# A change to a kernel

A Trainium2 kernel in Tile for eight cores. Each change is traced through the code before it is run; then its result is given, and at the end why.

## The inputs

From the reference program:

~~~python
D_MODEL = 1024
BATCH = 1
SEQ = 512
DEPTH = 2
GRID_W = 64
CTX_LEN = 256
N_MIXERS = 2
N_RET_LAYERS = (DEPTH + 1) // 2
N_CONV_LAYERS = DEPTH // 2
RET_HEADS = 4
RET_QK_DIM = D_MODEL // RET_HEADS
RET_V_DIM = 2 * RET_QK_DIM
RET_QK_TOTAL = RET_HEADS * RET_QK_DIM
RET_V_TOTAL = RET_HEADS * RET_V_DIM
RET_IN_DIM = 2 * RET_QK_TOTAL + 2 * RET_V_TOTAL
RET_CHUNK = 128
ROPE_AXES = (64, 96, 96)
ROPE_THETA = 10000.0
CONV_WIDTH = 31
N_EXPERTS = 64
TOP_K = 8
N_GROUPS = 8
TOPK_GROUPS = 4
EXPERT_DIM = 256
SHARED_DIM = 256
ROUTE_SCALE = 2.5
MOE_BLOCK = 128
NORM_EPS = 1e-6
LN_EPS = 1e-5
kernel_name = 'hybrid_retention_conformer_moe_dit'
_drawn_inputs = setup_float32
def setup_float32(seed: int = 0) -> dict:
    key = jax.random.key(0)
    ks = jax.random.split(key, 32)
    def nrm(k, shape, scale):
        return jax.random.normal(k, shape, jnp.float32) * scale
    D = D_MODEL
    p = 1.0 - 2.0 ** (-5.0 - np.arange(RET_HEADS))
    decay_base = jnp.asarray(np.log(p / (1.0 - p)), jnp.float32)
    return {
        'x': nrm(ks[0], (BATCH, SEQ, D), 1.0),
        'c': nrm(ks[1], (BATCH, D), 1.0),
        'ctx': nrm(ks[2], (BATCH, CTX_LEN, D), 1.0),
        'c_ctx': nrm(ks[3], (D,), 1.0),
        'mod_w': nrm(ks[4], (DEPTH, D, 6 * D), 0.5 * D ** -0.5),
        'mod_b': nrm(ks[5], (DEPTH, 6 * D), 0.02),
        'norms': 1.0 + nrm(ks[6], (DEPTH, 4, D), 0.05),
        'ret_w_in': nrm(ks[7], (N_RET_LAYERS, D, RET_IN_DIM), D ** -0.5),
        'ret_w_out': nrm(ks[8], (N_RET_LAYERS, RET_V_TOTAL, D), RET_V_TOTAL ** -0.5),
        'ret_decay': decay_base[None, None, :] + nrm(ks[9], (N_RET_LAYERS, 2, RET_HEADS), 0.1),
        'conv_w1': nrm(ks[10], (N_CONV_LAYERS, D, 2 * D), D ** -0.5),
        'conv_b1': nrm(ks[11], (N_CONV_LAYERS, 2 * D), 0.02),
        'conv_dw': nrm(ks[12], (N_CONV_LAYERS, CONV_WIDTH, D), CONV_WIDTH ** -0.5),
        'conv_b_dw': nrm(ks[13], (N_CONV_LAYERS, D), 0.02),
        'conv_ln_g': 1.0 + nrm(ks[14], (N_CONV_LAYERS, D), 0.05),
        'conv_ln_b': nrm(ks[15], (N_CONV_LAYERS, D), 0.02),
        'conv_w2': nrm(ks[16], (N_CONV_LAYERS, D, D), D ** -0.5),
        'conv_b2': nrm(ks[17], (N_CONV_LAYERS, D), 0.02),
        'moe_router': nrm(ks[18], (DEPTH, D, N_EXPERTS), D ** -0.5),
        'moe_bias': nrm(ks[19], (DEPTH, N_EXPERTS), 0.01),
        'moe_w1': nrm(ks[20], (DEPTH, N_EXPERTS, D, EXPERT_DIM), D ** -0.5),
        'moe_w3': nrm(ks[21], (DEPTH, N_EXPERTS, D, EXPERT_DIM), D ** -0.5),
        'moe_w2': nrm(ks[22], (DEPTH, N_EXPERTS, EXPERT_DIM, D), EXPERT_DIM ** -0.5),
        'shared_w1': nrm(ks[23], (DEPTH, D, SHARED_DIM), D ** -0.5),
        'shared_w3': nrm(ks[24], (DEPTH, D, SHARED_DIM), D ** -0.5),
        'shared_w2': nrm(ks[25], (DEPTH, SHARED_DIM, D), SHARED_DIM ** -0.5),
    }
def setup_float32(seed=0):
    import zlib
    import numpy as np
    out = dict(_drawn_inputs(seed))
    spreads = {}
    factors = {'conv_b1': 3.302, 'conv_ln_b': 3.652, 'conv_b2': 2.819}
    for name, (base, spread) in spreads.items():
        noise = np.random.default_rng([zlib.crc32(name.encode()), seed]).standard_normal(out[name].shape)
        drawn = base * np.exp(spread * noise) if base else spread * noise
        out[name] = __import__('jax').numpy.asarray(drawn.astype(out[name].dtype))
    for name, factor in factors.items():
        out[name] = (out[name] * factor).astype(out[name].dtype)
    return out
def setup_inputs():
    return {k: jnp.asarray(v).astype(jnp.bfloat16) for k, v in setup_float32(0).items()}
~~~

## The kernel

This version passes the check below. Parts that the changes do not touch are left out, as marked.

~~~python
import contextlib
import numpy as np
import concourse.bass as bass
import concourse.tile as tile
from concourse import mybir
BF = mybir.dt.bfloat16
F16 = mybir.dt.float16
F32 = mybir.dt.float32
I32 = mybir.dt.int32
U32 = mybir.dt.uint32
ALU = mybir.AluOpType
ACT = mybir.ActivationFunctionType
AX = mybir.AxisListType
RG = [list(range(8))]
EIGHT = ("core_a", "core_b", "hbm")
# ... lines 16 to 21 stand in the diff
        "ctx": (None, EIGHT, None),
        "c": (None, EIGHT),
        "c_ctx": (EIGHT,),
        "mod_w": (None, EIGHT, None),
        "ret_decay": (None, None, ("core_a", "core_b")),
        "ret_w_out": (None, EIGHT, None),
        "conv_dw": (None, None, EIGHT),
        "conv_b_dw": (None, EIGHT),
    }
def _rope_table():
    theta, axes, grid_w, t, l = 10000.0, (64, 96, 96), 64, 512, 256
    tok = np.arange(t)
    pos_lat = np.stack([np.full(t, l), tok // grid_w, tok % grid_w], -1).astype(np.float32)
    pos_ctx = np.stack([np.arange(l), np.zeros(l), np.zeros(l)], -1).astype(np.float32)
    pos = np.concatenate([pos_lat, pos_ctx], 0)
    parts = []
    for a, d in enumerate(axes):
        inv = np.float32(theta) ** (-np.arange(0, d, 2, dtype=np.float32) / np.float32(d))
        parts.append(pos[:, a : a + 1] * inv[None, :].astype(np.float32))
    ang = np.concatenate(parts, -1).astype(np.float32)
    return np.stack([np.cos(ang).T, np.sin(ang).T], 1).astype(np.float16)
def bc(ap, axis, n):
    t = ap.unsqueeze(axis)
    shape = list(t.shape)
    shape[axis] = n
    return t.to_broadcast(shape)
def kernel(tc, ins, outs):
    nc = tc.nc
    V, S, G, T, SY = nc.vector, nc.scalar, nc.gpsimd, nc.tensor, nc.sync
    out = outs[0]
    ins = {k: v[tuple(slice(None) for _ in v.shape)] for k, v in ins.items()}
    t_rope = nc.inline_tensor(np.ascontiguousarray(_rope_table()), name="rope_tab")
    t_pid = nc.inline_tensor(np.stack([np.arange(8), 8 * np.arange(8)], 1).astype(np.float32), name="pid_tab")
    t_tri = nc.inline_tensor((np.arange(64)[:, None] < np.arange(64)[None, :]).astype(np.float16), name="tri_tab")
    pair = (np.arange(8)[:, None] // 2 == np.arange(8)[None, :] // 2).astype(np.float32)
    t_hd = nc.inline_tensor(np.ascontiguousarray(pair[:, ::2]), name="head_tab")
    EN = mybir.EngineType
    st = contextlib.ExitStack()
    with st:
        st.enter_context(tc.manual_schedule(engines={EN.SP, EN.PE, EN.Pool, EN.Activation}))
        cst = st.enter_context(tc.tile_pool(name="cst", bufs=1))
# ... lines 63 to 66 left out
        psB = st.enter_context(tc.tile_pool(name="psB", bufs=3, space=bass.MemoryType.PSUM))
        dram = st.enter_context(tc.tile_pool(name="dram", bufs=2, space=bass.MemoryType.DRAM))
        def pa(shape=(128, 512), dt=F32):
            return psA.tile(list(shape), dt, tag="a", name="pa")
        def pb(shape=(128, 512), dt=F32):
            return psB.tile(list(shape), dt, tag="b", name="pb")
        def tt(o, a, b, op, eng=None):
            (eng or V).tensor_tensor(o, a, b, op)
        def exchange(*groups, behind=None):
            outs_ = [o for g in groups for o, _, _, _ in g]
            with tc.collective(replica_groups=RG, shared_outs=outs_, sems=len(groups)) as cc:
                incs = []
                for sem, g in zip(cc.sems, groups):
                    incs.append(
# ... lines 81 to 84 left out
                for sem, g, inc in zip(cc.sems, groups, incs):
                    cc.wait_inc(sem, inc, acquire=[o for o, _, _, _ in g])
# ... lines 87 to 96 left out
        def load(o, i):
# ... lines 98 to 103 left out
            paced.append(d)
        def free(o, i, eng=None):
            (eng or SY).dma_start(out=o, in_=i)
        def warm(n):
            ps = pa()
            for _ in range(n):
                T.matmul(ps[:], idh[:], zt[:, 0:512], start=True, stop=True)
        def table(name):
            S.preload_act_table_set(name)
        SILU, LNEXP = "silu_and_others", "natural_log_exp_and_others"
# ... lines 114 to 116 left out
        ep = early.enter_context(tc.tile_pool(name="early", bufs=1))
        table(LNEXP)
# ... lines 119 to 122 left out
        S.dma_start(out=cs[:, 0:1], in_=ins["c"].rearrange("a p -> p a"))
        S.dma_start(out=cs[:, 1:2], in_=ins["c_ctx"].unsqueeze(1))
# ... lines 125 to 127 left out
        G.memset(idf[:], 1.0)
        G.affine_select(idf[:], idf[:], [[1, 128]], ALU.is_equal, 0.0, base=0, channel_multiplier=-1)
        pid = SY.partition_id()
        pidg = G.partition_id()
# ... lines 132 to 148 left out
        S.dma_start(out=htab[:], in_=t_hd[:])
        trit = cst.tile([64, 64], F16, name="trit")
        S.dma_start(out=trit[:], in_=t_tri[:])
        def expert_parts(l, e, w, pid=pid):
            w1 = w[:, 0:2048].rearrange("p (k f) -> p k f", k=8)
            w3 = w[:, 2048:4096].rearrange("p (k f) -> p k f", k=8)
            w2 = w[:, 4096:6144].rearrange("p (c d) -> p c d", c=2)
            parts = []
            for t, nm, n in ((w1, "moe_w1", 8), (w3, "moe_w3", 8), (w2, "moe_w2", 2)):
                v = ins[nm][l].rearrange("e (k p) f -> e p k f", p=128)[bass.ds(pid * 8 + e, 1)]
                parts.append((t, v.rearrange("a p k f -> p (a k) f")))
# ... lines 160 to 165 left out
        def load_indirect(idx, w, which=(0, 1, 2)):
            for i in which:
                nm, k = (("moe_w1", 8), ("moe_w3", 8), ("moe_w2", 2))[i]
                G.indirect_dma_start(
                    w[:, i * 2048 : (i + 1) * 2048], None,
                    ins[nm].rearrange("l e (p k) f -> (l e p) (k f)", k=k),
# ... lines 172 to 192 left out
        G.memset(zt[:], 0.0)
# ... lines 194 to 203 left out
        eps6 = cst.tile([128, 1], F32, name="eps6")
        V.memset(eps6[:], 1e-6)
# ... lines 206 to 208 left out
        idh = cst.tile([128, 128], F16, name="idh")
        id_op = V.tensor_copy(idh[:], idf[:])
# ... lines 211 to 214 left out
        iota0 = cst.tile([128, 1], F32, name="iota0")
        onec = cst.tile([64, 1], F16, name="onec")
        V.memset(onec[:], 1.0)
        ones128 = cst.tile([128, 512], F16, name="ones128")
        V.memset(ones128[:], 1.0)
        ones64 = ones128[0:64, :]
        TW, CW = 896, 640
        Tt = ep.tile([128, TW], F32, name="Tt", tag="Tt")
        Ct = ep.tile([128, CW], F32, name="Ct")
        r0 = Tt
        r1 = ep.tile([128, TW], F32, name="r1")
        c0 = Ct
        c1 = ep.tile([128, CW], F32, name="c1")
        G.iota(r0[:], [[1, TW]], base=-384, channel_multiplier=-1, allow_small_or_imprecise_dtypes=True)
        G.iota(c0[:], [[1, CW]], base=128, channel_multiplier=-1, allow_small_or_imprecise_dtypes=True)
        iota1 = cst.tile([128, 1], F32, name="iota1")
        G.iota(iota1[:], [[0, 1]], base=1, channel_multiplier=1, allow_small_or_imprecise_dtypes=True)
        G.iota(iota0[:], [[0, 1]], base=0, channel_multiplier=1, allow_small_or_imprecise_dtypes=True)
        ejm = cst.tile([64, 8], F32, name="ejm")
        G.iota(ejm[:], [[-1, 8]], base=0, channel_multiplier=1, allow_small_or_imprecise_dtypes=True)
        e128 = cst.tile([64, 1], F32, name="e128")
        G.iota(e128[:], [[0, 1]], base=0, channel_multiplier=128, allow_small_or_imprecise_dtypes=True)
        sq = ep.tile([96, 1024], BF, name="sq", tag="xn")
        ssx = ep.tile([96, 1], F32, name="ssx")
        ssy = ep.tile([96, 1], F32, name="ssy")
        S.activation(sq[:, 576:1024], xt[:, 576:1024], ACT.Square, scale=1.0 / 32, accum_out=ssy[:])
# ... lines 241 to 267 stand in the diff
        mr1 = cst.tile([128, 8, 32], F32, name="mr1")
        xall = [ep.tile([128, 8, 4, 96], F16, name="xall%d" % i, tag="late%d" % i) for i in range(2)]
        exchange(
            [(mr1[:], ms1[:], "repeat", "R p f -> S p R f"), (xall[0][:], xnT[:, 0:4], "repeat", "R p k t -> S p R k t")],
            [(xall[1][:], xnT[:, 4:8], "repeat", "R p k t -> S p R k t")],
        )
        after(xnT[0:1, 7, 0:2])
        SY.dma_start(out=rope[:], in_=t_rope[:])
        SY.dma_start(out=wq, in_=win[:, :, bass.ds(hoff, 256)])
        SY.dma_start(out=wv[:], in_=win[:, :, bass.ds(pid * 256 + 2048, 256)])
        SY.dma_start(out=wg[:], in_=win[:, :, bass.ds(pid * 256 + 4096, 256)])
        after(xall[0][0:1, 0, 0, 0:2])
# ... lines 280 to 294 left out
        mtp = pa([128, 160], BF)
# ... lines 296 to 301 left out
        tp2 = pa([128, 8, 64], BF)
# ... lines 303 to 306 left out
        lg = cst.tile([128, 2], F32, name="lg")
        ab = cst.tile([128, 2], F32, name="ab")
        decf = cst.tile([128, 2], F32, name="decf")
        dec_op = V.tensor_copy(decf[:], dec[:])
        order(dec_op, xT_op)
        V.tensor_scalar(ab[:], decf[:], -1.0, None, ALU.mult)
        tt(ab[:], ab[:], decf[:], ALU.max)
        S.activation(ab[:], ab[:], ACT.Exp, scale=-1.0)
        S.activation(ab[:], ab[:], ACT.Ln, bias=1.0)
        V.tensor_scalar(lg[:], decf[:], 0.0, None, ALU.min)
        tt(lg[:], lg[:], ab[:], ALU.subtract)
        r1_op = V.tensor_scalar(r1[:], r0[:], -1.0, 0.0, ALU.mult, ALU.max)
        order(r1_op, xT_op)
# ... lines 320 to 332 stand in the diff
        A0 = cst.tile([128, 8, 2], F32, name="A0")
        V.scalar_tensor_tensor(A0[:], m0[:, 1, :, :], 1.0, bc(norm[:, 0, 0, :], 2, 2), ALU.add, ALU.mult)
# ... lines 335 to 347 stand in the diff
        kO = ep.tile([128, 768], F16, name="kO")
        qE = ep.tile([128, 512], F16, name="qE")
        qO = ep.tile([128, 512], F16, name="qO")
        def rope_proj(w, src, n, off, oE, oO, scale):
            raw = []
            for hf in range(2):
                ps = pa([128, n])
                for k in range(8):
                    T.matmul(
                        ps[:], w[:, k, :].rearrange("p (q two) -> p two q", two=2)[:, hf, :], src[:, k, :],
# ... lines 358 to 360 left out
                S.activation(r[:], ps[:], ACT.Copy, scale=scale)
                raw.append(r)
            co = rope[:, 0, off : off + n]
            si = rope[:, 1, off : off + n]
            a = ep.tile([128, n], F16, name="ra", tag="ra", bufs=2)
            b = ep.tile([128, n], F16, name="rb", tag="rb", bufs=2)
            tt(a[:], raw[0][:], co, ALU.mult)
            tt(b[:], raw[1][:], si, ALU.mult)
            tt(oE, a[:], b[:], ALU.subtract)
            a2 = ep.tile([128, n], F16, name="ra2", tag="ra", bufs=2)
            b2_ = ep.tile([128, n], F16, name="rb2", tag="rb", bufs=2)
            tt(a2[:], raw[0][:], si, ALU.mult)
            tt(b2_[:], raw[1][:], co, ALU.mult)
            tt(oO, a2[:], b2_[:], ALU.add)
# ... lines 375 to 380 stand in the diff
        vt = ep.tile([128, 6, 256], F16, name="vt", tag="late0")
        for j in range(6):
            ps = pa([128, 256])
            for k in range(8):
                lhs = u[:, k, j * 128 : (j + 1) * 128] if j < 4 else uc[:, k, (j - 4) * 128 : (j - 3) * 128]
                T.matmul(ps[:], lhs, wv[:, k, :], start=(k == 0), stop=(k == 7))
            S.copy(vt[:, j, :], ps[:])
        pT = ep.tile([128, 6, 512], F16, name="pT", tag="late1")
        for j in range(6):
            ps = pa()
            T.matmul(ps[:], kE[:, j * 128 : (j + 1) * 128], qE[:], start=True, stop=False)
            T.matmul(ps[:], kO[:, j * 128 : (j + 1) * 128], qO[:], start=False, stop=True)
# ... lines 393 to 396 left out
            tt(pT[:, j, :], ps[:], m, ALU.mult)
        sg = ep.tile([128, 2, 512], F16, name="sg", tag="sg")
        for c in range(2):
            ps = pa()
            for k in range(8):
                T.matmul(ps[:], wg[:, k, c * 128 : (c + 1) * 128], u[:, k, :], start=(k == 0), stop=(k == 7))
            S.activation(sg[:, c, :], ps[:], ACT.Silu)
# ... lines 404 to 406 left out
        ss = pb([1, 512])
# ... lines 408 to 416 left out
        for c in range(2):
            ps = pb()
            for j in range(6):
                T.matmul(ps[:], vt[:, j, c * 128 : (c + 1) * 128], pT[:, j, :], start=(j == 0), stop=(j == 5))
            tt(
                gt[:, c, :].rearrange("p (j s t) -> p s j t", s=8, j=4), ps[:].rearrange("p (s j t) -> p s j t", s=8, j=4),
# ... lines 423 to 425 left out
            S.activation(sqo[:], ps[:], ACT.Square)
            sqs.append(sqo)
        ys = ep.tile([128, 2, 4, 512], F16, name="ys", tag="u")
        rvh = [wbig.tile([64, 8, 512], F16, name="rvh0", tag="C"), ep.tile([64, 8, 512], F16, name="rvh1", tag="wqk")]
        for f in range(2):
            op = [pa() for _ in range(4)]
# ... lines 432 to 436 left out
            if f == 0:
                S.copy(sss[:], ss[:])
            for j in range(4):
                (V.tensor_copy if j % 2 else S.copy)(ys[:, f, j, :], op[j][:])
        table(LNEXP)
        mp2 = pb([128, 48])
# ... lines 443 to 453 left out
        hps = pa([64, 4])
        T.matmul(hps[:], sr[:], htab[:], start=True, stop=True)
        hs = ep.tile([64, 4], F32, name="hs")
        S.activation(hs[:], hps[:], ACT.Ln, bias=eps6[0:64, :])
        S.activation(hs[:], hs[:], ACT.Exp, scale=-0.5)
        hd = ep.tile([64, 4, 64], F16, name="hd")
        gn_op = V.tensor_tensor(hd[:], bc(idh[0:64, 0:64], 1, 4), bc(hs[:], 2, 64), ALU.mult)
        warm(4)
        yps = pb([128, 8, 64])
# ... lines 463 to 480 left out
        wk2 = st.enter_context(tc.tile_pool(name="wk2", bufs=1, reuse_waits="tile"))
        mp = st.enter_context(tc.tile_pool(name="mp", bufs=1, reuse_waits="tile"))
        sh0 = mp.tile([128, 6144], BF, name="sh0", tag="sh0")
        shared0 = load_shared(0, sh0)
        consts = {}
        def moe_prep(l):
            wr, mb = routers[l]
            shb = wk2.tile([128, 8, 64], F32, name="shb", tag="shb")
            V.tensor_copy(shb[:], bc(md[:, l * 6 + 3, :], 2, 64))
            shh = wk2.tile([128, 8, 64], F16, name="shh", tag="shh")
            V.tensor_copy(shh[:], shb[:])
            wrf = cst.tile([128, 8, 64], F32, name="wrf%d" % l, tag="wrf")
            S.copy(wrf[:], wr[:])
            wra = cst.tile([128, 8, 64], F32, name="wra%d" % l, tag="wra")
            tt(wra[:], wrf[:], bc(vecs[:, l * 3 + 1, :], 2, 64), ALU.mult)
# ... lines 496 to 500 left out
        def moe_consts(l):
            shb, shh, wrf, _, _, cE, shr = consts[l]
            ce = pa([64, 64])
            for k in range(8):
                T.matmul(ce[:], shb[:, k, :], wrf[:, k, :], start=(k == 0), stop=(k == 7))
            for g in range(2):
                sp = pa()
                for k in range(4):
                    T.matmul(sp[0:64, k * 128 : (k + 1) * 128], shh[:, g * 4 + k, :], idh[:], start=True, stop=True)
                S.copy(shr[:, g * 512 : g * 512 + 512], sp[0:64, :])
            S.copy(cE[:], ce[:])
        def rms64(s, eps=1e-6):
            ps = pa([128, 64])
            for k in range(8):
                T.matmul(ps[:], onesD[:], s[:, k, :], start=(k == 0), stop=(k == 7))
            r = wk2.tile([128, 64], F32, name="rstd", tag="rstd", bufs=2)
            S.activation(r[:], ps[:], ACT.Ln, bias=(eps6 if eps < 5e-6 else eps5)[:])
            S.activation(r[:], r[:], ACT.Exp, scale=-0.5)
            return r
        def square(y):
            s = wk2.tile([128, 8, 64], BF, name="rsq", tag="rsq")
            S.activation(s[:], y, ACT.Square)
            return s
        def residual(y, hold, A, mid=None, wr=0):
            s = square(y)
            warm(2)
            ya = wk2.tile([128, 8, 64], F32, name="rya", tag="rya", bufs=2)
            tt(ya[:], y, bc(A, 2, 64), ALU.mult)
            r = rms64(s)
            hn = res.tile([128, 8, 64], F32, name="h", tag="h")
            tt(ya[:], ya[:], bc(r[:], 1, 8), ALU.mult)
# ... lines 532 to 536 left out
        def scaled(hh, A):
            ha = wk2.tile([128, 8, 64], F32, name="pha", tag="rya", bufs=2)
            tt(ha[:], hh[:], bc(A, 2, 64), ALU.mult)
            return ha
        def modulated(ha, r, sh, eng=None):
            t = wk2.tile([128, 8, 64], F32, name="mt", tag="mt")
            tt(t[:], ha[:], bc(r[:], 1, 8), ALU.mult, eng)
            ub = wk2.tile([128, 8, 64], F16, name="ub", tag="ub")
            tt(ub[:], t[:], bc(sh, 2, 64), ALU.add, eng)
            return ub
        def emit(hh):
            hb_ = wk2.tile([128, 8, 64], BF, name="hb_", tag="ub")
            V.tensor_copy(hb_[:, 0:4], hh[:, 0:4])
            V.tensor_copy(hb_[:, 4:8], hh[:, 4:8])
            ob = mp.tile([64, 1024], BF, name="ob", tag="sh0")
            oall = [mp.tile([64, 8, 512], BF, name="oall%d" % g, tag=("rvo", "big")[g]) for g in range(2)]
            of = out[0].rearrange("(r t) f -> t r f", r=8)
            for g in range(2):
                ps = pa([64, 4, 128], BF)
                for k in range(4):
                    T.transpose(ps[:, k, :], hb_[:, g * 4 + k, :], idb[:])
                (S.copy if g else V.tensor_copy)(ob[:, g * 512 : g * 512 + 512], ps[:].rearrange("t k p -> t (k p)"))
# ... lines 559 to 561 left out
        def finish(y, hold, A):
            s = square(y)
            warm(2)
            ya = wk2.tile([128, 8, 64], F32, name="rya", tag="rya", bufs=2)
            tt(ya[:], y, bc(A, 2, 64), ALU.mult)
            r = rms64(s)
            warm(6)
            hb_ = wk2.tile([128, 8, 64], BF, name="hb_", tag="ub")
            ob = mp.tile([64, 1024], BF, name="ob", tag="sh0")
            oa = [mp.tile([64, 2, 8, 256], BF, name="oall%d" % g, tag=("rvo", "big")[g]) for g in range(2)]
            oall = [oa[g // 2][:, g % 2] for g in range(4)]
            of = out[0].rearrange("(r t) f -> t r f", r=8)
            for g in range(4):
                k2, f2 = slice(2 * g, 2 * g + 2), slice(256 * g, 256 * g + 256)
                y_op = V.tensor_tensor(ya[:, k2], ya[:, k2], bc(r[:], 1, 2), ALU.mult)
# ... lines 577 to 579 left out
                ps = pa([64, 2, 128], BF)
                for k in range(2):
                    T.transpose(ps[:, k, :], hb_[:, g * 2 + k, :], idb[:])
                S.copy(ob[:, f2], ps[:].rearrange("t k p -> t (k p)"))
# ... lines 584 to 586 left out
        def debug(l_sh, A):
            ha = scaled(h, A)
            r = rms64(square(h[:]))
            t = wk2.tile([128, 8, 64], F32, name="mt", tag="mt")
            tt(t[:], ha[:], bc(r[:], 1, 8), ALU.mult)
            tt(t[:], t[:], bc(l_sh, 2, 64), ALU.add)
            emit(t)
        def r7():
            return mp.tile([128, 6144], BF, name="r7", tag="rvo")
        def x15():
            return mp.tile([128, 6144], BF, name="x15", tag="sh0")
        def wide(tag):
            return wbig.tile([128, 6144], BF, name="wide" + tag, tag=tag)
        moe_prep(0)
        h = residual(yps[:], h, vecs[:, 0, :], lambda: moe_consts(0))
        if STOP == "u0":
            return debug(md[:, 3, :], vecs[:, 1, :])
# ... lines 604 to 615 stand in the diff
            SY.dma_start(out=rows[0:31, :], in_=ins["conv_dw"][0])
            SY.dma_start(out=rows[31:39, :], in_=ins["conv_ln_g"][0].rearrange("(r p) -> r p", p=128))
            SY.dma_start(out=rows[39:47, :], in_=ins["conv_ln_b"][0].rearrange("(r p) -> r p", p=128))
            SY.dma_start(out=rows[47:55, :], in_=ins["conv_b2"][0].rearrange("(r p) -> r p", p=128))
            cb = cst.tile([128, 3], BF, name="cb")
            b1 = ins["conv_b1"][0].unsqueeze(1)
            SY.dma_start(out=cb[:, 0:1], in_=b1[bass.ds(pid * 128, 128), :])
            SY.dma_start(out=cb[:, 1:2], in_=b1[bass.ds(pid * 128 + 1024, 128), :])
            SY.dma_start(out=cb[:, 2:3], in_=ins["conv_b_dw"].rearrange("a p -> p a"))
            return rows, cb
# ... lines 626 to 634 left out
        def behind(e):
            if e < 6:
                if e == 4:
                    late["e0"] = expert_parts(1, 0, we(), pidg)
                return free(*late["e0"][1][e - 4], G)
            q = e - 2
            G.dma_start(out=mw[q], in_=ins["mod_w"][q // 3, :, (q % 3) * 2048 : (q % 3 + 1) * 2048])
        def load_cw1(w, cw1):
            c1_ = kp(ins["conv_w1"][0])
            for g in (1, 0):
                free(cw1[:, g], c1_[:, :, bass.ds(pidg * 128 + 1024 * g, 128)], G)
            free(w[:, 2:4], cw2_rows(0, 2), G)
        def load_cw2(wc):
# ... lines 648 to 650 left out
            _, e0 = expert_parts(1, 0, late["e0"][0])
            free(*e0[2])
            return w
        def prep1(rows, cb):
            rtp = pa([128, 56], BF)
# ... lines 656 to 661 left out
            diag = mp.tile([128, PT, 128], BF, name="diag", tag="sh0")
# ... lines 663 to 667 left out
        def moe(l, hh, shared, experts):
            _, _, _, wra, mb5, cE, shr = consts[l]
            acc = accs[l]
            s = square(hh[:])
            lgq = pa([64, 64])
            for k in range(8):
                T.matmul(lgq[:], hh[:, k, :], wra[:, k, :], start=(k == 0), stop=(k == 7))
            lgp = pa([64, 72])
            for k in range(8):
                T.matmul(lgp[:, 64:65], s[:, k, :], onesD[:, 0:1], start=(k == 0), stop=(k == 7))
            rt_ = wk2.tile([64, 1], F32, name="rt_", tag="rt_")
            S.activation(rt_[:], lgp[:, 64:65], ACT.Ln, bias=eps6[0:64, :])
            S.activation(rt_[:], rt_[:], ACT.Exp, scale=-0.5)
            ha = scaled(hh, vecs[:, l * 3 + 1, :])
            sc = wk2.tile([64, 64], F32, name="sc", tag="sc")
            V.scalar_tensor_tensor(sc[:], lgq[:], rt_[:, 0:1], cE[:], ALU.mult, ALU.add)
            S.activation(sc[:], sc[:], ACT.Exp, scale=-1.0)
            S.activation(sc[:], sc[:], ACT.Ln, bias=1.0)
            S.activation(sc[:], sc[:], ACT.Exp, scale=-1.0)
            ud = uds[l]
            uts, utbs = [], []
            for g in range(2):
                hp_ = pa()
                for k in range(4):
                    T.transpose(hp_[0:64, k * 128 : (k + 1) * 128], ha[:, g * 4 + k, :], idf[:])
                utb = wk2.tile([64, 512], F16, name="utb", tag="utb%d" % g)
                S.activation(utb[:], hp_[0:64, :], ACT.Copy, scale=rt_[:, 0:1])
                utbs.append(utb)
                uts.append(wk2.tile([64, 512], F16, name="ut", tag="ut%d" % g))
            tt(uts[0][:], utbs[0][:], shr[:, 0:512], ALU.add, G)
            r = rms64(s)
            table(SILU)
            warm(4)
            bi = wk2.tile([64, 8, 8], F32, name="bi", tag="bi")
            tt(bi[:].rearrange("p a b -> p (a b)"), sc[:], mb5[:], ALU.add)
            g8 = wk2.tile([64, 8, 8], F32, name="g8", tag="g8")
            for g in range(8):
                V.max(g8[:, g, :], bi[:, g, :])
            gs = wk2.tile([64, 8], F32, name="gs", tag="gs")
            tt(gs[:], g8[:, :, 0], g8[:, :, 1], ALU.add)
            gm = wk2.tile([64, 8], F32, name="gm", tag="gm")
            V.max(gm[:], gs[:])
            gp = wk2.tile([64, 8], F32, name="gp", tag="gp")
            V.tensor_scalar(gp[:], gs[:], gm[:, 3:4], 1.0, ALU.is_ge, ALU.subtract)
            mk = wk2.tile([64, 8, 8], F32, name="mk", tag="mk")
            V.scalar_tensor_tensor(mk[:], bc(gp[:], 2, 8), 1e30, bi[:], ALU.mult, ALU.add)
            m8 = wk2.tile([64, 8], F32, name="m8", tag="m8")
            V.max(m8[:], mk[:].rearrange("p a b -> p (a b)"))
            mkh = wk2.tile([64, 64], F16, name="mkh", tag="mkh")
            V.tensor_scalar(mkh[:], mk[:].rearrange("p a b -> p (a b)"), m8[:, 7:8], None, ALU.is_ge)
            wT = pa([64, 64], F16)
            T.transpose(wT[:], mkh[:], idh[0:64, 0:64])
            warm(11)
            wTs = wk2.tile([64, 64], F16, name="wTs", tag="wTs")
            V.tensor_copy(wTs[:], wT[:])
            ws = wk2.tile([64, 64], F32, name="ws", tag="ws")
            sm = wk2.tile([64, 1], F32, name="sm", tag="sm")
            V.scalar_tensor_tensor(ws[:], mk[:].rearrange("p a b -> p (a b)"), m8[:, 7:8], sc[:], ALU.is_ge, ALU.mult, accum_out=sm[:])
            V.reciprocal(sm[:], sm[:])
            wsh = wk2.tile([64, 64], F16, name="wsh", tag="wsh")
            V.tensor_scalar(wsh[:], ws[:], sm[:, 0:1], 2.5, ALU.mult, ALU.mult)
            sel = wk2.tile([64, 512], F16, name="sel", tag="sel")
            with tc.collective(replica_groups=RG, shared_outs=[ud[:], sel[:]], sems=3) as cc:
# ... lines 731 to 733 left out
                tt(uts[1][:], utbs[1][:], shr[:, 512:1024], ALU.add, G)
# ... lines 735 to 737 left out
                if l == 0:
                    zero_acc(0, (1,), lambda t, v: free(t, v, G))
                else:
                    free(*expert_parts(1, 4, experts[4], pidg)[1][2], G)
                cc.wait_inc(cc.sems[1], i1, acquire=[sel[:]])
                cc.wait_inc(cc.sems[0], i0, acquire=[ud[:]])
                cc.wait_inc(cc.sems[2], i2, acquire=[ud[:]])
            exps = dict(experts)
            after(sel[0:1, 0:2])
            exps[5], e5 = expert_parts(l, 5, x15() if l else wide("A"))
            e4 = expert_parts(l, 4, exps[4])[1]
            free(*(e4[1] if l else e5[0]))
            incl = wk2.tile([64, 512], F16, name="incl", tag="incl")
            V.tensor_tensor_scan(incl[:], ones64, sel[:], 0.0, ALU.mult, ALU.add)
            ub = modulated(ha, r, md[:, l * 6 + 3, :], G)
# ... lines 753 to 817 stand in the diff
            sm2 = wk2.tile([64, 4], F32, name="sm2", tag="sm2")
# ... lines 819 to 827 stand in the diff
                sp_ = pa([128, 2])
                T.matmul(sp_[0:64, 0:1], trit[:], b2h[:], start=True, stop=True)
                T.matmul(sp_[0:1, 1:2], b2h[:], onec[:], start=True, stop=True)
                V.tensor_copy(stc, sp_[0:64, 0:1])
                nov = wk2.tile([1, 1], I32, name="nov", tag="nov")
                V.tensor_copy(nov[:], sp_[0:1, 1:2])
                return nov
            def spare(j):
                d = blkt("spd", [64, 2], F32, 2)
                V.scalar_tensor_tensor(d[:, 0:1], pidc[:, 0:1], 8.0 * j, stc, ALU.add, ALU.subtract)
                tt(d[:, 1:2], d[:, 0:1], b2c, ALU.is_lt)
# ... lines 839 to 845 stand in the diff
                bp = pa([128, 66])
                T.matmul(bp[:, 0:2], ssel[:], rc[:], start=True, stop=True)
                T.matmul(bp[:, 2:66], ssel[:], idh[0:64, 0:64], start=True, stop=True)
                srow = mp.tile([128, 64], F16, name="srow", tag="srow%d" % (j > 0))
                V.tensor_copy(srow[:], bp[:, 2:66])
                io = blkt("io", [128, 1], F32, 2)
# ... lines 852 to 862 stand in the diff
            load(*e5[1])
            load(*e5[2])
            exps[6] = load_expert(l, 6, wide("B"), load)
            exps[7] = load_expert(l, 7, r7(), load)
            s1, s3, s2 = shared
            sp = pa([128, 4, 64])
            for i, wsh in enumerate((s1, s3)):
                for c in range(2):
                    for k in range(8):
                        T.matmul(sp[:, i * 2 + c, :], wsh[:, k, c * 128 : c * 128 + 128], ub[:, k, :], start=(k == 0), stop=(k == 7))
            ssil = wk2.tile([128, 2, 64], F32, name="ssil", tag="ssil")
            S.activation(ssil[:], sp[:, 0:2, :], ACT.Silu)
            shT = wk2.tile([128, 2, 64], F16, name="shT", tag="shT")
# ... lines 876 to 882 stand in the diff
                    T.matmul(yo[:, k, :], s2[:, c, k * 128 : (k + 1) * 128], shT[:, c, :], start=(k == 0 and c == 0), stop=False)
            hTs = []
            def second(e):
                y = gemm2(exps[e], hTs[e], slot_w(disp[e]))
                if e == 6 and l == 0:
                    late["l1"] = load_layer1a()
                scatter(y, disp[e][1])
# ... lines 890 to 907 stand in the diff
                    late["w"] = conv_bufs()
                if e in (2, 3, 4):
# ... lines 910 to 916 stand in the diff
                second(8)
# ... lines 918 to 924 stand in the diff
                            load_indirect(o[3], wov)
                            od = d_idx(*o[0:3])
                            ohT = gemm1(wov, xpose(od[0], True), True)
                            scatter(gemm2(wov, ohT, slot_w(od)), od[1])
                over[0] = False
                table(LNEXP)
                if l == 0:
                    late["prep"] = prep1(*late["l1"])
                inc = cc.remote_dma_broadcast_einops(
                    rv[:], acc[0:512, :], remote_sem=cc.sems[0], rearrange="R (S t) f -> S t R f"
# ... lines 935 to 942 left out
            for k in range(8):
                for r_ in range(8):
                    T.matmul(
                        yo[:, k, :], rv[:, r_, k * 128 : (k + 1) * 128], idh[0:64, 0:64],
# ... lines 947 to 952 left out
        wc, cw1 = late["w"]
        rt, cbf, diag = late["prep"]
        upad = mp.tile([128, 542], F16, name="upad")
        G.memset(upad[:, 0:15], 0.0)
        G.memset(upad[:, 527:542], 0.0)
# ... lines 958 to 960 left out
        ub = wk2.tile([128, 8, 64], F16, name="ub", tag="ub")
        for g in range(2):
            k4 = slice(4 * g, 4 * g + 4)
            t_op = V.tensor_tensor(ha[:, k4], ha[:, k4], bc(r[:], 1, 4), ALU.mult)
            if g:
                order(t_op, u_op)
            u_op = V.tensor_tensor(ub[:, k4], ha[:, k4], bc(md[:, 6, k4], 2, 64), ALU.add)
        ua = mp.tile([128, 2, 8, 4, 64], F16, name="ua", tag="rvo")
        cw2 = late["cw2"]
        experts1 = {0: late["e0"][0]}
        def behind_ua():
            routers.append(load_router(1, G))
            free(cw2[:, 4:6], cw2_rows(6, 8), G)
            experts1[1], e1 = expert_parts(1, 1, we(), pidg)
            free(*e1[0], G)
# ... lines 976 to 980 left out
        table(SILU)
        warm(9)
        za = pa()
        zg = pa()
# ... lines 985 to 994 left out
        cw2 = [wc[:, 2, :], wc[:, 3, :]] + [cw2[:, i, :] for i in range(6)]
        cf = mp.tile([128, 3, 512], F32, name="cf", tag="big")
        mp3 = pa([128, 32])
        mods(mp3, 48, 80, 48)
        ms3 = wk2.tile([128, 32], F32, name="ms3", tag="ms3")
        mr3 = wk2.tile([128, 8, 32], F32, name="mr3", tag="mr3")
        th = cf[:, 0, :]
        S.activation(th, zg[:], ACT.Tanh, scale=0.5, bias=cbf[:, 1:2])
# ... lines 1003 to 1014 left out
        cv = pa()
        for i in range(PT):
            T.matmul(cv[:], diag[:, i, :], upad[:, i : i + 512], start=(i == 0), stop=(i == PT - 1))
        table(LNEXP)
        cvs = mp.tile([128, 512], F16, name="cvs", tag="oh", bufs=2)
        tt(cvs[:], cv[:], dv, ALU.add)
        cr = mp.tile([128, 8, 64], F16, name="cr", tag="ug", bufs=2)
        sh1 = wide("A")
        shared1 = load_shared(1, sh1, None)
        exchange(
            [(cr[:], cvs[:], "rearrange", "R p (S t) -> S p R t")],
            behind=lambda: load_shared(1, sh1, lambda t, v: free(t, v, G)),
# ... lines 1027 to 1034 left out
        mup = pa([128, 64])
# ... lines 1036 to 1038 left out
        tt(dc, cr[:], bc(mup[:], 1, 8), ALU.subtract)
# ... lines 1040 to 1042 left out
        tt(dg, dc, bc(rt[:, 31:39], 2, 64), ALU.mult)
        r = rms64(s, 1e-5)
        table(SILU)
        warm(6)
        us = mp.tile([128, 8, 64], F16, name="us", tag="ug", bufs=2)
        yc = pa([128, 8, 64])
        for g in range(2):
            k4 = slice(4 * g, 4 * g + 4)
            g_op = V.tensor_tensor(dg[:, k4], dg[:, k4], bc(r[:], 1, 4), ALU.mult)
            if g:
                order(g_op, b_op)
            b_op = V.tensor_tensor(dg[:, k4], dg[:, k4], bc(rt[:, 39 + 4 * g : 43 + 4 * g], 2, 64), ALU.add)
            S.activation(us[:, k4], dg[:, k4], ACT.Silu)
# ... lines 1056 to 1061 left out
        table(LNEXP)
        ycs = cf[:, 0, :].rearrange("p (a b) -> p a b", a=8)
        tt(ycs, yc[:], bc(rt[:, 47:55], 2, 64), ALU.add)
# ... lines 1065 to 1068 left out
~~~

## The check

Each version is built for the chip and then run in the instruction-level simulator with its race detector on. The run must end, and the outputs must be finite and agree with the reference within bounds. A version can fail by a data race, a semaphore race, a deadlock, NaN or inf, wrong values, a read of memory that it has not written, or a refusal by the build. The simulator fills memory that was never written with NaN and refuses most reads of bytes that still belong to an earlier tile. Tile gives a tile its slot at its first write; tiles of one tag take their slots in the order in which the code first writes them, while other ready work may be reordered; a deadlock over slots is found when the kernel is built.

## Change 1, to the kernel above

~~~diff
--- before.py
+++ after.py
@@ -16,6 +16,7 @@
 D = 1024
 NTOK = 512
 STOP = None
+CAP = 112
 def input_shard_spec():
     return {
         "x": (None, EIGHT, None),
@@ -241,27 +242,27 @@
         sq_op = V.scalar_tensor_tensor(sq[:, 0:576], xt[:, 0:576], 1.0 / 1024, xt[:, 0:576], ALU.mult, ALU.mult, accum_out=ssx[:])
         order(sq_op, id_op)
         tt(ssx[:], ssx[:], ssy[:], ALU.add)
-        rx = ep.tile([96, 1], F32, name="rx")
-        S.activation(rx[:], ssx[:], ACT.Ln, bias=eps6[0:96, :])
-        S.activation(rx[:], rx[:], ACT.Exp, scale=-0.5)
         scv = cst.tile([128, 2], F16, name="scv")
         sce = cst.tile([128, 2], F32, name="sce")
         S.activation(sce[:], cs[:], ACT.Exp, scale=-1.0)
         S.activation(sce[:], sce[:], ACT.Ln, bias=1.0)
+        rx = ep.tile([96, 1], F32, name="rx")
+        S.activation(rx[:], ssx[:], ACT.Ln, bias=eps6[0:96, :])
+        S.activation(rx[:], rx[:], ACT.Exp, scale=-0.5)
         S.activation(sce[:], sce[:], ACT.Exp, scale=-1.0)
         scv_op = V.tensor_tensor(scv[:], sce[:], cs[:], ALU.mult)
         V.tensor_copy(idb[:], idf[:])
         xn = ep.tile([96, 1024], F16, name="xn", tag="xn")
         xn_op = V.tensor_scalar(xn[:], xt[:], rx[:, 0:1], None, ALU.mult)
+        tp = pa([128, 8, 96], F16)
+        for k in range(8):
+            T.transpose(tp[:, k, :], xn[:, k * 128 : (k + 1) * 128], idh[0:96, 0:96])
+        xnT = ep.tile([128, 8, 96], F16, name="xnT")
         mp1 = pa([128, 32])
         for j in range(16):
             T.matmul(mp1[:, 2 * j : 2 * j + 2], mw0[:, j * 128 : (j + 1) * 128], scv[:], start=True, stop=True)
         ms1 = cst.tile([128, 32], F32, name="ms1")
         S.copy(ms1[:], mp1[:])
-        tp = pa([128, 8, 96], F16)
-        for k in range(8):
-            T.transpose(tp[:, k, :], xn[:, k * 128 : (k + 1) * 128], idh[0:96, 0:96])
-        xnT = ep.tile([128, 8, 96], F16, name="xnT")
         order(scv_op, xn_op)
         xT_op = V.tensor_copy(xnT[:, 0:4], tp[:, 0:4])
         S.copy(xnT[:, 4:8], tp[:, 4:8])
@@ -320,13 +321,6 @@
         V.tensor_scalar(r0[:], r0[:], 0.0, None, ALU.max)
         c1_op = V.tensor_scalar(c1[:], c0[:], -1.0, 768.0, ALU.mult, ALU.add)
         order(c1_op, xT_op)
-        S.activation(c0[:], c0[:], ACT.Exp, scale=lg[:, 0:1])
-        S.activation(c1[:], c1[:], ACT.Exp, scale=lg[:, 1:2])
-        S.activation(r0[:], r0[:], ACT.Exp, scale=lg[:, 0:1])
-        S.activation(r1[:], r1[:], ACT.Exp, scale=lg[:, 1:2])
-        table(SILU)
-        G.affine_select(r0[:], r0[:], [[1, TW]], ALU.is_ge, 0.0, base=-384, channel_multiplier=-1)
-        G.affine_select(r1[:], r1[:], [[-1, TW]], ALU.is_ge, 0.0, base=384, channel_multiplier=1)
         m0 = cst.tile([128, 2, 8, 2], F32, name="m0")
         V.tensor_reduce(m0[:].rearrange("p a b c -> p (a b c)"), mr1[:].rearrange("p r f -> p f r"), AX.X, ALU.add)
         tt(m0[:], m0[:], bc(modb[:, 0:2, :], 3, 2), ALU.add)
@@ -335,13 +329,15 @@
         u = ep.tile([128, 8, 512], F16, name="u", tag="u")
         uc = ep.tile([128, 8, 256], F16, name="uc")
         for k in range(8):
-            xa = xall[k // 4]
-            u_last = V.tensor_scalar(
-                u[:, k, :].rearrange("p (r t) -> p r t", r=8), xa[:, :, k % 4, 0:64],
-                A0[:, k, 0:1], m0[:, 0, k, 0:1], ALU.mult, ALU.add,
-            )
+            uo = u[:, k, :].rearrange("p (r t) -> p r t", r=8)
+            xa = xall[k // 4][:, :, k % 4, 0:64]
+            if k in (2, 5, 7):
+                S.activation(uo, xa, ACT.Identity, scale=A0[:, k, 0:1], bias=m0[:, 0, k, 0:1])
+            else:
+                u_last = V.tensor_scalar(uo, xa, A0[:, k, 0:1], m0[:, 0, k, 0:1], ALU.mult, ALU.add)
+        for k in range(8):
             S.activation(
-                uc[:, k, :].rearrange("p (r t) -> p r t", r=8), xa[:, :, k % 4, 64:96],
+                uc[:, k, :].rearrange("p (r t) -> p r t", r=8), xall[k // 4][:, :, k % 4, 64:96],
                 ACT.Identity, scale=A0[:, k, 1:2], bias=m0[:, 0, k, 1:2],
             )
         kE = ep.tile([128, 768], F16, name="kE")
@@ -375,6 +371,13 @@
         warm(10)
         rope_proj(wk, u, 512, 0, kE[:, 0:512], kO[:, 0:512], 1.0)
         rope_proj(wq, u, 512, 0, qE[:], qO[:], 1.0 / 16)
+        S.activation(c0[:], c0[:], ACT.Exp, scale=lg[:, 0:1])
+        S.activation(c1[:], c1[:], ACT.Exp, scale=lg[:, 1:2])
+        S.activation(r0[:], r0[:], ACT.Exp, scale=lg[:, 0:1])
+        S.activation(r1[:], r1[:], ACT.Exp, scale=lg[:, 1:2])
+        table(SILU)
+        G.affine_select(r0[:], r0[:], [[1, TW]], ALU.is_ge, 0.0, base=-384, channel_multiplier=-1)
+        G.affine_select(r1[:], r1[:], [[-1, TW]], ALU.is_ge, 0.0, base=384, channel_multiplier=1)
         rope_proj(wk, uc, 256, 512, kE[:, 512:768], kO[:, 512:768], 1.0)
         tt(Ct[:], c0[:], c1[:], ALU.add, G)
         tt(Tt[:], r0[:], r1[:], ALU.add, G)
@@ -604,12 +607,12 @@
         ejs = cst.tile([64, 8], F32, name="ejs")
         ej_op = V.tensor_scalar(ejs[:], ejm[:], pidc[:, 1:2], None, ALU.is_equal)
         order(ej_op, u_last)
-        selp = cst.tile([64, 8, 128], F16, name="selp")
-        V.tensor_copy(selp[:], bc(ejs[:], 2, 128))
-        srp = pa([128, 8, 64])
+        selp = cst.tile([64, 8, CAP], F16, name="selp")
+        V.tensor_copy(selp[:], bc(ejs[:], 2, CAP))
+        srp = pa([CAP, 8, 64])
         for j in range(8):
             T.matmul(srp[:, j, :], selp[:, j, :], idh[0:64, 0:64], start=True, stop=True)
-        selr = cst.tile([128, 8, 64], F16, name="selr")
+        selr = cst.tile([CAP, 8, 64], F16, name="selr")
         V.tensor_copy(selr[:], srp[:])
         def load_layer1a():
             rows = cst.tile([55, 128], BF, name="rows")
@@ -753,65 +756,60 @@
             over = [False]
             def blkt(nm, shape, dt, bufs):
                 if over[0] and nm in ("ug", "y", "oh"):
-                    v = urs[:, ("ug", "y", "oh").index(nm) + 1, 0 : int(np.prod(shape[1:]))]
+                    v = over_rows[0 : shape[0], ("ug", "y", "oh").index(nm), 0 : int(np.prod(shape[1:]))]
                     return v.rearrange("p (k s) -> p k s", k=8) if nm == "ug" else v
                 if over[0]:
                     return mp.tile(shape, dt, name=nm + "o", tag=nm + "o")
                 return mp.tile(shape, dt, name=nm, tag=nm, bufs=bufs)
             def d_idx(sl, io, row):
-                ps = pa()
+                ps = pa((CAP, 512))
                 T.matmul(ps[:], sl, incl[:], start=True, stop=True)
-                tki = blkt("tki", [128, 1], F32, 4)
-                ix = blkt("ix", [128, 1], U32, 4)
-                oh = blkt("oh", [128, 512], F16, 2)
-                V.scalar_tensor_tensor(oh[:], ps[:], io, ones128[:], ALU.is_lt, ALU.mult, accum_out=ix[:])
+                tki = blkt("tki", [CAP, 1], F32, 4)
+                ix = blkt("ix", [CAP, 1], U32, 4)
+                oh = blkt("oh", [CAP, 512], F16, 2)
+                V.scalar_tensor_tensor(oh[:], ps[:], io, ones128[0:CAP, :], ALU.is_lt, ALU.mult, accum_out=ix[:])
                 ur = (urs[:, 0, :] if over[0] else urs[:, len(disp), :])
                 G.indirect_dma_start(ur[:], None, ud[:], bass.IndirectOffsetOnAxis(ap=ix[:, 0:1], axis=0))
-                V.scalar_tensor_tensor(tki[:], ix[:], 512.0, iota0[:], ALU.is_equal, ALU.mult)
-                six = blkt("six", [128, 1], U32, 9)
+                V.scalar_tensor_tensor(tki[:], ix[:], 512.0, iota0[0:CAP, :], ALU.is_equal, ALU.mult)
+                six = blkt("six", [CAP, 1], U32, 9)
                 tt(six[:], ix[:], tki[:], ALU.add)
                 return ur, six, row
             def slot_w(d):
-                wc = blkt("wc", [128, 1], F32, 3)
-                wtmp = blkt("wtmp", [128, 64], F16, 2)
+                wc = blkt("wc", [CAP, 1], F32, 3)
+                wtmp = blkt("wtmp", [CAP, 64], F16, 2)
                 V.scalar_tensor_tensor(wtmp[:], d[0][:, 1024:1088], 1.0, d[2], ALU.mult, ALU.mult, accum_out=wc[:])
                 return wc
-            def xpose(ur, dyn, two=False):
-                tp = pa([128, 8, 128], F16)
+            def xpose(ur, dyn):
+                tp = pa([128, 8, CAP], F16)
                 for k in range(8):
                     src = ur[:, 0:1024].rearrange("t (q k) -> t k q", k=8)[:, k, :] if dyn else ur[:, k * 128 : (k + 1) * 128]
-                    T.transpose(tp[:, k, :], src, idh[:])
-                ug = blkt("ug", [128, 8, 128], F16, 2)
-                if two:
-                    V.tensor_copy(ug[:, 0:4], tp[:, 0:4])
-                    S.copy(ug[:, 4:8], tp[:, 4:8])
-                else:
-                    S.copy(ug[:], tp[:])
+                    T.transpose(tp[:, k, :], src, idh[0:CAP, 0:CAP])
+                ug = blkt("ug", [128, 8, CAP], F16, 2)
+                V.tensor_copy(ug[:, 0:4], tp[:, 0:4])
+                S.copy(ug[:, 4:8], tp[:, 4:8])
                 return ug
             def gemm1(w, ug, dyn):
-                hp = pa([128, 4, 128])
-                for i in range(2):
-                    wi = w[:, i * 2048 : i * 2048 + 2048].rearrange("p (k f) -> p k f", k=8)
-                    for c in range(2):
+                sil = blkt("sil", [128, 2, CAP], F32, 2)
+                hT = blkt("hT", [128, 2, CAP], F16, 2)
+                for c in range(2):
+                    hp = pa([128, 2, CAP])
+                    for i in range(2):
+                        wi = w[:, i * 2048 : i * 2048 + 2048].rearrange("p (k f) -> p k f", k=8)
                         for k in range(8):
                             st_ = wi[:, k, :].rearrange("p (q c) -> p c q", c=2)[:, c, :] if dyn else wi[:, k, c * 128 : c * 128 + 128]
-                            T.matmul(hp[:, i * 2 + c, :], st_, ug[:, k, :], start=(k == 0), stop=(k == 7))
-                sil = blkt("sil", [128, 2, 128], F32, 2)
-                S.activation(sil[:], hp[:, 0:2, :], ACT.Silu)
-                hT = blkt("hT", [128, 2, 128], F16, 2)
-                tt(hT[:], sil[:], hp[:, 2:4, :], ALU.mult)
+                            T.matmul(hp[:, i, :], st_, ug[:, k, :], start=(k == 0), stop=(k == 7))
+                    S.activation(sil[:, c, :], hp[:, 0, :], ACT.Silu)
+                    tt(hT[:, c, :], sil[:, c, :], hp[:, 1, :], ALU.mult)
                 return hT
             def gemm2(w, hT, wc):
                 w2 = w[:, 4096:6144].rearrange("p (c d) -> p c d", c=2)
-                y = blkt("y", [128, 1024], F16, 4)
-                for f in range(2):
-                    yp = pa()
-                    for c in range(2):
-                        T.matmul(yp[:], hT[:, c, :], w2[:, c, f * 512 : (f + 1) * 512], start=(c == 0), stop=(c == 1))
-                    if f:
-                        V.tensor_scalar(y[:, 512:1024], yp[:], wc[:, 0:1], None, ALU.mult)
-                    else:
-                        S.activation(y[:, 0:512], yp[:], ACT.Copy, scale=wc[:, 0:1])
+                y = blkt("y", [CAP, 1024], F16, 4)
+                yp = [pb((CAP, 512)) for _ in range(2)]
+                for c in range(2):
+                    for f in range(2):
+                        T.matmul(yp[f][:], hT[:, c, :], w2[:, c, f * 512 : (f + 1) * 512], start=(c == 0), stop=(c == 1))
+                S.activation(y[:, 0:512], yp[0][:], ACT.Copy, scale=wc[:, 0:1])
+                V.tensor_scalar(y[:, 512:1024], yp[1][:], wc[:, 0:1], None, ALU.mult)
                 return y
             def scatter(y, six):
                 G.indirect_dma_start(acc[:], bass.IndirectOffsetOnAxis(ap=six[:, 0:1], axis=0), y[:], None, compute_op=ALU.add)
@@ -819,9 +817,9 @@
             b2c, stc = sm2[:, 0:1], sm2[:, 1:2]
             cnt = incl[:, 511:512]
             def count_spares():
-                t3 = wk2.tile([64, 3], F32, name="t3", tag="t3")
-                for i in range(3):
-                    V.tensor_scalar(t3[:, i : i + 1], cnt, 128.0 * (i + 1), None, ALU.is_gt)
+                t3 = wk2.tile([64, 4], F32, name="t3", tag="t3")
+                for i in range(4):
+                    V.tensor_scalar(t3[:, i : i + 1], cnt, float(CAP) * (i + 1), None, ALU.is_gt)
                 V.tensor_reduce(b2c, t3[:], AX.X, ALU.add)
                 b2h = wk2.tile([64, 1], F16, name="b2h", tag="b2h")
                 V.tensor_copy(b2h[:], b2c)
@@ -839,7 +837,7 @@
                 oh1 = blkt("oh1", [64, 1], F32, 2)
                 V.scalar_tensor_tensor(oh1[:], d[:, 0:1], 0.0, d[:, 1:2], ALU.is_ge, ALU.mult)
                 rc = blkt("rc", [64, 2], F16, 2)
-                V.tensor_scalar(rc[:, 0:1], d[:, 0:1], 1.0, 128.0, ALU.add, ALU.mult)
+                V.tensor_scalar(rc[:, 0:1], d[:, 0:1], 1.0, float(CAP), ALU.add, ALU.mult)
                 V.tensor_copy(rc[:, 1:2], e128[:])
                 ssel = mp.tile([64, 128], F16, name="ssel", tag="ssel%d" % (j > 0))
                 V.tensor_copy(ssel[:], oh1[:].to_broadcast([64, 128]))
@@ -852,11 +850,13 @@
                 tt(io[:], bp[:, 0:1], iota1[:], ALU.add)
                 wi = blkt("wi", [128, 1], U32, 2)
                 V.scalar_tensor_tensor(wi[:], bp[:, 1:2], l * 8192.0 - 1.0, iota1[:], ALU.add, ALU.add)
-                return ssel[:], io[:, 0:1], srow[:], wi[:, 0:1]
-            urs = mp.tile([128, 9, 1088], F16, name="urs", tag="big")
+                return ssel[:, 0:CAP], io[0:CAP, 0:1], srow[0:CAP, :], wi[:, 0:1]
+            urs_ = mp.tile([128, 9, 1088], F16, name="urs", tag="big")
+            urs = urs_[0:CAP]
+            over_rows = urs_[:, 1:4, :]
             disp = []
             for e in range(3):
-                disp.append(d_idx(selp[:, e, :], iota1[:, 0:1], selr[:, e, :]))
+                disp.append(d_idx(selp[:, e, :], iota1[0:CAP, 0:1], selr[0:CAP, e, :]))
             after(disp[0][0][0:1, 0:2])
             if l:
                 load(*e5[0])
@@ -876,7 +876,7 @@
             tt(shT[:], ssil[:], sp[:, 2:4, :], ALU.mult)
             nov = count_spares()
             warm(8)
-            ug = xpose(disp[0][0], False, True)
+            ug = xpose(disp[0][0], False)
             yo = pb([128, 8, 64])
             for k in range(8):
                 for c in range(2):
@@ -890,18 +890,15 @@
                 if l == 0 and 4 <= e < 8:
                     behind(e)
             for e in range(8):
-                if e >= 6:
-                    second(e - 1)
                 hTs.append(gemm1(exps[e], ug, False))
                 ug = xpose(disp[e + 1][0], e == 7)
                 for n in ((3, 4), (5,), (6,), (7,))[e] if e < 4 else ():
-                    disp.append(d_idx(selp[:, n, :], iota1[:, 0:1], selr[:, n, :]))
+                    disp.append(d_idx(selp[:, n, :], iota1[0:CAP, 0:1], selr[0:CAP, n, :]))
                 if e == 0:
                     spr = spare(0)
                 if e == 4:
                     disp.append(d_idx(*spr[0:3]))
-                if 0 < e < 6:
-                    second(e - 1)
+                second(e)
                 if e == 2:
                     spw = we()
                 if e == 3 and l == 0:
@@ -910,7 +907,6 @@
                     load_indirect(spr[3], spw, (e - 2,))
                 if e == 4:
                     exps[8] = spw
-            second(7)
             rv = mp.tile([64, 8, 1024], F16, name="rv", tag="rvo")
             with tc.collective(replica_groups=RG, shared_outs=[rv[:]], sems=1) as cc:
                 hTs.append(gemm1(exps[8], ug, True))
@@ -918,7 +914,7 @@
                 nv = nc.values_load(nov[0:1, 0:1], min_val=0, max_val=64)
                 over[0] = True
                 with tc.If(nv > 8):
-                    for j in range(1, 4):
+                    for j in range(1, 5):
                         with (tc.If(nv > 8 * j) if j > 1 else contextlib.nullcontext()):
                             o = spare(j)
                             wov = mp.tile([128, 6144], BF, name="wov", tag="sh0")
~~~

### Trace

1. Hunks in order.
 - `CAP = 112` is added.
 - Prologue: the `rx` activations move between the second and third `sce` activations, and the `tp` transposes move ahead of the `mp1` matmuls.
 - The decay `Exp`s on `c0`, `c1`, `r0`, `r1`, `table(SILU)` and both `affine_select`s move behind the first two `rope_proj` calls.
 - `u` for k = 2, 5, 7 moves to ScalarE; `uc` gets its own loop.
 - `selp`, `srp`, `selr` take CAP slots.
 - `d_idx`, `slot_w`, `xpose`, `gemm1`, `gemm2` use CAP. `gemm1` takes two `hp` banks, and `gemm2` takes two tag "b" banks in place of tag "a".
 - `count_spares` has four thresholds; `rc` is scaled by CAP; `spare` returns slices.
 - `urs_` keeps 128 partitions, with views `urs` and `over_rows`.
 - `second(e)` runs in trip e; the spare loop is `range(1, 5)`.

2. Prologue. SP, PE, Pool and Activation keep written order; VectorE is scheduled. ScalarE: `sce` Exp, `sce` Ln, `rx` Ln, `rx` Exp, `sce` Exp, then `S.copy(ms1[:], mp1[:])`. Could PE wait on something behind it? `tp` needs `xn`, which needs `rx`. `mp1` needs `scv`, which follows `xn_op` by `order(scv_op, xn_op)` and needs the last `sce` Exp. None of these needs a later PE or ScalarE instruction, so no cycle forms. `tp` and `mp1` are separate tiles, and `sq` precedes `xn` in tag "xn" as before.

3. Decay table. Does an `Exp` run under the wrong set? `table(LNEXP)` precedes it, and the printed activations between the block's old place and its new one use `Identity` or `Copy`. The Trainium skill's ScalarE page says cheap functions such as copy and identity stand in every set. `table(SILU)` moves with the block and still precedes the `sg` Silu. The printed reads of the four arrays are `tt(Ct[:], c0[:], c1[:], ALU.add, G)` and its `Tt` twin, on Pool behind the selects. The `Exp`s work in place after the VectorE preparation. Closed.

4. `u` split. VectorE writes k = 0, 1, 3, 4, 6; ScalarE writes 2, 5, 7; each k is written once. `scale=A0[:, k, 0:1]` and `bias=m0[:, 0, k, 0:1]` are fp32 per-partition operands, written by VectorE earlier, and compute the same affine. `u_last` is now k = 6, still a VectorE op, so `order(ej_op, u_last)` is defined. The `uc` loop names `xall[k // 4]` afresh, so it does not use a stale `xa`. `vt` and `pT` take the `xall` slots later, after these reads.

5. Slot arithmetic. Block 0 covers ranks 1..112 through `iota1[0:CAP, 0:1]`. A count above 112, 224, 336, 448 adds a spare each, so at most four; 5 × 112 = 560 covers 512 tokens. A spare with d = 0 gets `rc` = 112 and io = 113..224; d = 3 gets 448 and io = 449..560. Is fp16 exact? Every value is a multiple of 16, and the largest, about 40 × 112 = 4480, is exact.
 Should `e128` have become 112 too? It feeds `wi`, an index into weight rows of (l e p) with 128 p, so 128 is right, and `bp`, `io`, `wi` stay 128 tall.

6. Do enough spares run? Assignments total 512 × 8 = 4096. Each spare implies more than 112 further assignments of its expert, so spares number at most 36. One regular block plus `range(1, 5)` gives 5 × 8 = 40. A core whose number exceeds the total has all-zero `ssel`: `ps` is 0, every rank counts, `ix` is 512, and `six` becomes 512 plus the partition, the existing padding route.

7. Shapes. `ps` [112,512] = `selp[:, e, :]` [64,112] against `incl` [64,512]. `ones128[0:CAP, :]`, `iota0[0:CAP, :]`, `selr[0:CAP, e, :]` and `srow[0:CAP, :]` all have 112 rows from partition 0, so no quadrant mismatch arises. `tp` is 8 × 112 × 2 = 1792 bytes, within one bank; each transpose starts at a multiple of 224 bytes and has an even count, as the Trainium skill's PSUM page needs for 2-byte transposes. The identity `idh[0:CAP, 0:CAP]` fits a 112-row source. `hp` is 2 × 112 × 4 = 896 bytes. `srp` is 2048 bytes. `[CAP, 512]` fp32 is one bank.

8. Accumulation groups. In `gemm1` the i = 0 group ends at k = 7 before i = 1 starts in that bank, so the bit clear harms nothing. In `gemm2` the f = 0 and f = 1 groups interleave over c, but `yp[0]` and `yp[1]` are different tiles and banks. `yo` is another tile, so its open sum is not cleared by `yp` starts. Writing 112 partitions sets bits through 127, but every later group in these tiles begins with start=True. Engine reads beside PE writes in one bank are ordered by Tile.

9. Tag "b" has `bufs=3`. `yo` stays open from the shared expert until the `rv` matmuls, holding one; `yp` needs two. Does a third request land on the slot of `yo`? Slots come from the free pool, not a fixed rotation, so the next pair takes the two slots that ScalarE and VectorE release. Trip 0: `yp` takes the two others; trip 1 waits for `S.activation(y[:, 0:512], ...)` and `V.tensor_scalar(y[:, 512:1024], ...)` of trip 0, which need `slot_w(disp[0])` and no later PE work. Trip 7, `second(8)` and the `If` body repeat this. Three suffice exactly. `yps` was consumed by `residual` before layer 0.

10. Loop order. Trip 0: gemm1(0), transpose of `disp[1]`, d_idx 3 and 4, `spare(0)`, second(0). `disp` lengths at the calls are 3, 4, then 5, 6, 7, and 8 for the spare in trip 4, so `urs[:, len(disp), :]` runs to index 8 of 9. Trip e reads `disp[e + 1]`: trip 2 reads 3, trip 4 reads 5, trip 7 reads 8, all appended earlier. `hTs[e]` is appended before `second(e)`. For e = 5, 6, 7 the order is what it was; only 0 to 4 move earlier.

11. Weight slots. `spw = we()` in trip 2 now follows second(2), so at least as many weight tiles have been consumed as before. In trip 4 `behind(4)` takes its `we()` before the last `load_indirect` into `spw`. Does that reverse first writes? `spw` was first written in trip 2, so the tag order holds. The Pool queue may wait there for a weight tile of an earlier expert; PE needs for that only gathers already queued ahead. The depth of `we()` is left out. Scatter 4 on Pool likewise follows all nine gathers.

12. Overflow views. `over_rows` is rows 1..3 of `urs_`; indices 0..2 match the old +1. `ug` takes 128 partitions × 896, split as 8 × 112; partitions 112..127 are first written by the copies and then read. `y` takes 1024 of 1088 and `oh` 512. Row 0 stays the gather target. The earlier rows 1..3 were used in trips 1 to 3. `urs_` is assigned before any `blkt` call reads it.

13. Leftover callers. `xpose` lost its third argument: `xpose(disp[0][0], False)`, `xpose(disp[e + 1][0], e == 7)` and `xpose(od[0], True)` inside `gemm1(wov, ..., True)` all match two parameters. `rv` takes tag "rvo" after second(7) has read `exps[7]`, still so. `t3` grows by 4 bytes; other tiles shrink.

14. Weighing. No printed line yields a certain fault. The riskiest new access is the `yp` pair beside the long-lived `yo` in three tag "b" slots, closed by `yp = [pb((CAP, 512)) for _ in range(2)]` with free-pool allocation; next is spare capacity, closed by 36 ≤ 40. The forecast is a pass, with the remaining doubt in the hidden slot counts.

Verdict before the run: it passes the check (chance of passing: 83 in 100).

### Result

The version deadlocked.

~~~text
concourse.bass_interp.DeadlockException: Deadlock detected!
Tile pb_1961 (needed by I-1866, BassTileConditionalBlock from kernel.py::916) is waiting for a slot of tag 'b' of pool 'psB' (bufs=3); only 1 of that tag's slots is held (by pb_1124), but this control-flow block can't start until as many are free as its body uses.
If the tiles on a line above must be live at the same time, raise bufs= for their tag or give some of them another tag.
Core 0, ins I-2290, InstLoadActFuncSet from kernel.py::113 deadlocked waiting for instruction I-1866, BassTileConditionalBlock from kernel.py::916 to start in instruction I-2290
Core 0, ins I-2292, InstMatmult from kernel.py::659 deadlocked waiting for instruction I-1940, InstMatmult from kernel.py::800 to start in instruction I-2292
Core 0, ins I-2292, InstMatmult from kernel.py::659 deadlocked waiting for instruction I-2152, InstMatmult from kernel.py::800 to start in instruction I-2292
Core 0, ins I-2292, InstMatmult from kernel.py::659 deadlocked waiting for instruction I-1866, BassTileConditionalBlock from kernel.py::916 to start in instruction I-2292
Core 0, ins I-2294, InstTensorCopy from kernel.py::661 deadlocked waiting for instruction I-2292, InstMatmult from kernel.py::659 to complete in instruction I-2294
Core 0, ins I-2294, InstTensorCopy from kernel.py::661 deadlocked waiting for instruction I-1940, InstMatmult from kernel.py::800 to start in instruction I-2294
Core 0, ins I-2294, InstTensorCopy from kernel.py::661 deadlocked waiting for instruction I-2152, InstMatmult from kernel.py::800 to start in instruction I-2294
Core 0, ins I-2294, InstTensorCopy from kernel.py::661 deadlocked waiting for instr
~~~

## Why change 1 failed

Another version passed the same check. Against the failing version:

~~~diff
--- before.py
+++ after.py
@@ -804,7 +804,7 @@
             def gemm2(w, hT, wc):
                 w2 = w[:, 4096:6144].rearrange("p (c d) -> p c d", c=2)
                 y = blkt("y", [CAP, 1024], F16, 4)
-                yp = [pb((CAP, 512)) for _ in range(2)]
+                yp = [(pa if over[0] else pb)((CAP, 512)) for _ in range(2)]
                 for c in range(2):
                     for f in range(2):
                         T.matmul(yp[f][:], hT[:, c, :], w2[:, c, f * 512 : (f + 1) * 512], start=(c == 0), stop=(c == 1))
~~~

`yp = [pb((CAP, 512)) for _ in range(2)]` moves `gemm2` from tag "a" to tag "b" of `psB`, which has `bufs=3`. `gemm2` also runs inside `with tc.If(nv > 8)`, under `for j in range(1, 5)`, so the block's body requests 4 × 2 = 8 "b" tiles.

`yo = pb([128, 8, 64])` is opened by the shared expert before the block and still written by the `rv` matmuls after it. The message does not say `yo`, but pb_1124 must be it: only one slot is held, and `yo` holds one at least until its `rv` matmuls are done. Two slots are free.

The rule comes from the message: a control-flow block "can't start until as many are free as its body uses". Two free slots did not satisfy it, so the body counts for more than two of the tag's three slots. That each call alone needs only a pair does not let the block start. `yo` cannot be released, because its last matmuls need `rv`, which is filled from `acc` after the block's `scatter` calls. The block I-1866 waits for `yo`, and `yo` waits for the block.

The repair's `(pa if over[0] else pb)` takes "b" out of the body, because `over[0] = True` stands before the `If`. It cures the cycle. Before the change, `gemm2` used `pa()` there.

On a chip. The build stops while the instructions are being ordered, so no program exists and nothing reaches a chip.

The trace in hindsight. Step 9 went wrong: "Trip 7, `second(8)` and the `If` body repeat this. Three suffice exactly." It counted two live tiles per call plus `yo`, and assumed that the `If` block could start on the two slots that `yo` leaves, because each call in it needs only a pair. The arithmetic holds for the straight-line trips; it was never tested for a block scheduled as one unit.

The printed code showed the danger: `bufs=3`, `yo` open across `with tc.If(nv > 8):`, and four `gemm2` calls in that body. The block's whole demand for "b" had to be set against the two slots left. Step 14 named the right access but repeated the same closing reason.

Step 12 is loose too: rows 1 to 3 are transposed in trips 0 to 2 by `xpose(disp[e + 1][0], e == 7)`, and `slot_w` reads them in trips 1 to 3. That changes nothing. The 36 spares against 40 places of step 6 recount correctly.

To carry over. When a change gives a helper another PSUM tag, find every call inside a `tc.If` and check that, where a tile of that tag is live across the block, the tag's `bufs` less such tiles leaves as many slots free at the block's start as the whole body uses.
